# Second and final RMS norms: token statistic by one ones-matmul and a Ln/Exp root into SBUF, with the second modulation moved behind it

A Trainium2 kernel in raw Bass, reviewed for correctness before it was run.

## The reference

~~~python
import math
import jax, jax.numpy as jnp
from jax import lax
import numpy as np
D_MODEL = 2048
BATCH = 1
SEQ = 512
DEPTH = 1
GRID_W = 64
HEAD_DIM = 128
MIX_WIDTH = D_MODEL
NA_WIDTH = MIX_WIDTH // 2
DA_WIDTH = MIX_WIDTH - NA_WIDTH
NA_HEADS = NA_WIDTH // HEAD_DIM
DA_HEADS = DA_WIDTH // HEAD_DIM
DA_QK_DIM = HEAD_DIM // 2
NA_WIN_ROWS_MAX = 8
NA_WIN_COLS = 16
T5_BUCKETS = 32
T5_MAX_DIST = 128
D_FF = -(-8 * D_MODEL // (3 * 256)) * 256
Q_BLOCK = 128
EPS = 1e-6
PROJ_WIDTH = 3 * NA_WIDTH + 2 * DA_HEADS * 2 * DA_QK_DIM + DA_WIDTH
kernel_name = "hybrid_na_diffattn_adaln_block"
def rms_norm(x, g):
    xf = x.astype(jnp.float32)
    y = xf * lax.rsqrt(jnp.mean(xf * xf, axis=-1, keepdims=True) + EPS)
    return (y * g.astype(jnp.float32)).astype(x.dtype)
def neighbourhood_attention(q, k, v, rpb):
    B, S, H, dh = q.shape
    rows = S // GRID_W
    kr = min(NA_WIN_ROWS_MAX, rows)
    kc = NA_WIN_COLS
    qg = q.reshape(B, rows, GRID_W, H, dh)
    kg = k.reshape(B, rows, GRID_W, H, dh)
    vg = v.reshape(B, rows, GRID_W, H, dh)
    r = jnp.arange(rows)
    row_start = jnp.clip(r - kr // 2, 0, rows - kr)
    key_rows = row_start[:, None] + jnp.arange(kr)[None, :]
    k_band = kg[:, key_rows]
    v_band = vg[:, key_rows]
    cidx = jnp.arange(GRID_W)
    col_start = jnp.clip(cidx - kc // 2, 0, GRID_W - kc)
    in_win = (cidx[None, :] >= col_start[:, None]) & (cidx[None, :] < col_start[:, None] + kc)
    rel_r = key_rows - r[:, None] + NA_WIN_ROWS_MAX - 1
    rel_c = jnp.clip(cidx[None, :] - cidx[:, None], -(kc - 1), kc - 1) + NA_WIN_COLS - 1
    bias = rpb.astype(jnp.float32)[:, rel_r[:, None, :, None], rel_c[None, :, None, :]]
    s = jnp.einsum('brqhd,brjkhd->bhrqjk', qg, k_band).astype(jnp.float32) * (dh ** -0.5)
    s = s + bias[None]
    s = jnp.where(in_win[:, None, :], s, -jnp.inf)
    p = jax.nn.softmax(s.reshape(B, H, rows, GRID_W, kr * GRID_W), axis=-1)
    p = p.reshape(B, H, rows, GRID_W, kr, GRID_W).astype(v.dtype)
    o = jnp.einsum('bhrqjk,brjkhd->brqhd', p, v_band)
    return o.reshape(B, S, H * dh)
def t5_bucket(rel):
    nb = T5_BUCKETS // 2
    ret = jnp.where(rel > 0, nb, 0)
    n = jnp.abs(rel)
    max_exact = nb // 2
    nf = jnp.maximum(n, 1).astype(jnp.float32)
    large = max_exact + (jnp.log(nf / max_exact) / math.log(T5_MAX_DIST / max_exact)
                         * (nb - max_exact)).astype(jnp.int32)
    large = jnp.minimum(large, nb - 1)
    return ret + jnp.where(n < max_exact, n, large)
def differential_attention(q, k, v, t5_table, lam):
    B, S, H, _, dq = q.shape
    nblk = S // Q_BLOCK
    kpos = jnp.arange(S)
    q_blocks = jnp.moveaxis(q.reshape(B, nblk, Q_BLOCK, H, 2, dq), 1, 0)
    starts = jnp.arange(nblk) * Q_BLOCK
    table = t5_table.astype(jnp.float32)
    scale = dq ** -0.5
    def block_fn(args):
        qb, start = args
        qpos = start + jnp.arange(Q_BLOCK)
        bias = jnp.transpose(table[t5_bucket(kpos[None, :] - qpos[:, None])], (2, 0, 1))
        s = jnp.einsum('bqhmd,bkhmd->bhmqk', qb, k).astype(jnp.float32) * scale
        s = s + bias[None, :, None]
        p = jax.nn.softmax(s, axis=-1)
        a = (p[:, :, 0] - lam * p[:, :, 1]).astype(v.dtype)
        return jnp.einsum('bhqk,bkhd->bqhd', a, v)
    o = lax.map(block_fn, (q_blocks, starts))
    return jnp.moveaxis(o, 0, 1).reshape(B, S, H, v.shape[-1])
def setup_inputs(seed: int = 0) -> dict:
    key = jax.random.key(seed)
    ks = jax.random.split(key, 20)
    f32 = jnp.float32
    D = D_MODEL
    nrm = lambda k, shape, s: jax.random.normal(k, shape, f32) * s
    return {
        "x": nrm(ks[0], (BATCH, SEQ, D), 1.0),
        "c": nrm(ks[1], (BATCH, D), 1.0),
        "w_ada": nrm(ks[2], (DEPTH, D, 6 * D), 0.5 * D ** -0.5),
        "b_ada": nrm(ks[3], (DEPTH, 6 * D), 0.01),
        "norm1_g": 1.0 + nrm(ks[4], (DEPTH, D), 0.02),
        "w_in": nrm(ks[5], (DEPTH, D, PROJ_WIDTH), D ** -0.5),
        "na_rpb": nrm(ks[6], (DEPTH, NA_HEADS, 2 * NA_WIN_ROWS_MAX - 1, 2 * NA_WIN_COLS - 1), 0.5),
        "na_out_g": 1.0 + nrm(ks[7], (DEPTH, NA_WIDTH), 0.02),
        "da_lambda": nrm(ks[8], (DEPTH, 4, DA_QK_DIM), 0.1),
        "da_subln_g": 1.0 + nrm(ks[9], (DEPTH, HEAD_DIM), 0.02),
        "t5_table": nrm(ks[10], (T5_BUCKETS, DA_HEADS), 0.5),
        "w_out": nrm(ks[11], (DEPTH, MIX_WIDTH, D), MIX_WIDTH ** -0.5),
        "norm2_g": 1.0 + nrm(ks[12], (DEPTH, D), 0.02),
        "w_gate": nrm(ks[13], (DEPTH, D, D_FF), D ** -0.5),
        "w_up": nrm(ks[14], (DEPTH, D, D_FF), D ** -0.5),
        "w_down": nrm(ks[15], (DEPTH, D_FF, D), D_FF ** -0.5),
        "final_g": 1.0 + nrm(ks[16], (D,), 0.02),
    }
def reference(x, c, w_ada, b_ada, norm1_g, w_in, na_rpb, na_out_g, da_lambda, da_subln_g,
              t5_table, w_out, norm2_g, w_gate, w_up, w_down, final_g):
    B, S, D = x.shape
    cs = jax.nn.silu(c)
    o1 = NA_WIDTH
    o2 = o1 + NA_WIDTH
    o3 = o2 + NA_WIDTH
    o4 = o3 + DA_HEADS * 2 * DA_QK_DIM
    o5 = o4 + DA_HEADS * 2 * DA_QK_DIM
    for layer in range(DEPTH):
        mod = cs @ w_ada[layer] + b_ada[layer]
        sh1, sc1, g1, sh2, sc2, g2 = jnp.split(mod, 6, axis=-1)
        h = rms_norm(x, norm1_g[layer]) * (1 + sc1[:, None]) + sh1[:, None]
        proj = h @ w_in[layer]
        na_q = proj[..., :o1].reshape(B, S, NA_HEADS, HEAD_DIM)
        na_k = proj[..., o1:o2].reshape(B, S, NA_HEADS, HEAD_DIM)
        na_v = proj[..., o2:o3].reshape(B, S, NA_HEADS, HEAD_DIM)
        da_q = proj[..., o3:o4].reshape(B, S, DA_HEADS, 2, DA_QK_DIM)
        da_k = proj[..., o4:o5].reshape(B, S, DA_HEADS, 2, DA_QK_DIM)
        da_v = proj[..., o5:].reshape(B, S, DA_HEADS, HEAD_DIM)
        na_o = rms_norm(neighbourhood_attention(na_q, na_k, na_v, na_rpb[layer]), na_out_g[layer])
        lam_init = 0.8 - 0.6 * math.exp(-0.3 * layer)
        lp = da_lambda[layer].astype(jnp.float32)
        lam = jnp.exp(jnp.sum(lp[0] * lp[1])) - jnp.exp(jnp.sum(lp[2] * lp[3])) + lam_init
        da_o = differential_attention(da_q, da_k, da_v, t5_table, lam)
        da_o = (rms_norm(da_o, da_subln_g[layer]) * (1.0 - lam_init)).reshape(B, S, DA_WIDTH)
        mix = jnp.concatenate([na_o, da_o], axis=-1) @ w_out[layer]
        x = x + g1[:, None] * mix
        h2 = rms_norm(x, norm2_g[layer]) * (1 + sc2[:, None]) + sh2[:, None]
        ff = (jax.nn.silu(h2 @ w_gate[layer]) * (h2 @ w_up[layer])) @ w_down[layer]
        x = x + g2[:, None] * ff
    return rms_norm(x, final_g)
_drawn_inputs = setup_inputs
def setup_inputs(seed=0):
    import zlib
    import numpy as np
    out = dict(_drawn_inputs(seed))
    spreads = {}
    factors = {'b_ada': 3.978,
     'norm1_g': 8.0,
     'na_out_g': 8.0,
     'da_lambda': 5.745,
     'da_subln_g': 8.0,
     't5_table': 2.825,
     'norm2_g': 8.0,
     'final_g': 2.906}
    for name, (base, spread) in spreads.items():
        noise = np.random.default_rng([zlib.crc32(name.encode()), seed]).standard_normal(out[name].shape)
        drawn = base * np.exp(spread * noise) if base else spread * noise
        out[name] = __import__('jax').numpy.asarray(drawn.astype(out[name].dtype))
    for name, factor in factors.items():
        out[name] = (out[name] * factor).astype(out[name].dtype)
    return out
~~~

## The kernel before

This version passed the check below.

Parts that the change does not touch are left out, as marked.

~~~python
import math
from contextlib import ExitStack
import numpy as np
import concourse.bass as bass
from concourse import mybir
from concourse.alu_op_type import AluOpType as ALU
F32 = mybir.dt.float32
F32R = mybir.dt.float32r
ACT = mybir.ActivationFunctionType
AX = mybir.AxisListType
P = 128
D = 2048
S = 512
KT = D // P
QB = S // P
NH = 16
NAH = 8
GW = 64
WIN = 16
RR, RC = 15, 31
GR = S // GW
TC = GW // QB
SUB = 8
SW = SUB * GR
NSUB = GW // SUB
NA_FROM = (5, 3, 1, 0)
NA_WIDTH = (3, 4, 4, 3)
NA_SKIP = (0, 0, 0, SW)
FF = 5632
FT = FF // P
CH = 4
FC = FT // CH
HALF = KT // 2
PW = HALF * P
DK = (6, 5)
HS = S // 2
NPL = 4
FS = FT - NPL
NF = 7
CD = 2
FD = FT // CD
EPS = 1e-6
LAM_INIT = 0.8 - 0.6 * math.exp(-0.3 * 0)
BIG = 1e30
LAG = 1
BW = 2 * (NAH - 1) * GW
RAW_A, RAW_B = 6, 4
FIRST = 2
KA, KB = 8, 5
NK = KA + KB
# ... lines 51 to 53 left out
AO = 8
ADA = {"na4": (6, -6), "da4": (2, 48 - 2 * (NAH + 1)), "da6": (8, 56 - 8 * NK)}
ADA_O = 72
MIX_POOL = 12
# ... lines 58 to 61 left out
PAD = 64
SPLIT_NO = {"A11": 0, "A22": 2, "S3": 3, "S2": 4, "S1": 5, "A12": 6, "S4": 8}
FORM_SLOT = {"A11": 0, "A22": 1, "S2": 0, "S3": 3, "S1": 4, "A12": 1, "S4": 3}
FORM_RAW = {"A11": 0, "A22": 3, "S2": 3, "S3": 0, "S1": 2, "A12": 1, "S4": 1}
# ... lines 66 to 70 left out
def layer(nc, x, c, w_ada, b_ada, norm1_g, w_first, w_in, rpb, na_g, lam_p, sub_g, t5, w_out, norm2_g, w_gu, w_down,
          final_g, out):
    ctx = ExitStack()
    with ctx:
        def sb(name, cols, dt=F32, parts=P):
            return ctx.enter_context(nc.sbuf_tensor(name, [parts, cols], dt))
        def sem(name):
            return ctx.enter_context(nc.semaphore(name))
        def bank(name):
            return ctx.enter_context(nc.psum_tensor(name, [P, S], F32))
        h_at = (nc.sbuf_base + 31) // 32 * 32
        H = sb("H", 2 * KT * S, F32R)
        H_hi, H_lo = H[:, 0:KT * S], H[:, KT * S:2 * KT * S]
        x_at = (nc.sbuf_base + 31) // 32 * 32
        X = sb("X", KT * S)
# ... lines 86 to 110 left out
        LINE = 128
# ... lines 112 to 118 left out
        TW = HALF * HS
# ... lines 120 to 137 left out
        PT = [[split_att[:, S * (2 * i + w):S * (2 * i + w + 1)] for w in range(2)] for i in range(2)]
# ... lines 139 to 151 left out
        rpb_d = nc.dram_tensor("rpb_d", [2 * PAD + NAH * RR * RC], F32, kind="Internal")
        t5_d = nc.dram_tensor("t5_d", [NAH, 1024], F32, kind="Internal")
        f_d = nc.dram_tensor("f_d", [FT, P, S], F32, kind="Internal")
        keys_d = nc.dram_tensor("keys_d", [NK, P, S], F32, kind="Internal")
        PS = ctx.enter_context(nc.psum_tensor("PS", [P, 2 * S], F32))
# ... lines 157 to 172 left out
        key_stored = [sem(f"key_stored{i}") for i in range(4)]
        mod_dot, s1_made, xn_made = sem("mod_dot"), sem("s1_made"), sem("xn_made")
        b1_ready, sq_folded = sem("b1_ready"), sem("sq_folded")
        shift_ready, shift_hi, h_shifted = sem("shift_ready"), sem("shift_hi"), sem("h_shifted")
        c_in, x_in, par_in, xb_in = sem("c_in"), [sem(f"x_in{i}") for i in range(8)], sem("par_in"), \
            [sem(f"xb_in{i}") for i in range(4)]
        tab_in, tab_ready, tab_out = sem("tab_in"), sem("tab_ready"), sem("tab_out")
        const_ready, id_ready = sem("const_ready"), sem("id_ready")
        c_spread, cs_ready = sem("c_spread"), sem("cs_ready")
        sq_made, sq_summed = sem("sq_made"), sem("sq_summed")
        mod_ready, h_hi, h_ready = sem("mod_ready"), sem("h_hi"), sem("h_ready")
        lam_dot, lam_exp, lam_ready = sem("lam_dot"), sem("lam_exp"), sem("lam_ready")
        log_made, root_made, rstd_made = sem("log_made"), sem("root_made"), sem("rstd_made")
        stat_made = sem("stat_made")
        last_sq, last_added, diag_made, rstd_spread = sem("last_sq"), sem("last_added"), sem("diag_made"), sem("rstd_spread")
        q_high, k_high, v_high, t_high = sem("q_high"), sem("k_high"), sem("v_high"), sem("t_high")
        q_out, k_out, v_out = sem("q_out"), sem("k_out"), sem("v_out")
        scored, biased, exped = sem("scored"), sem("biased"), sem("exped")
        inv_made, lam_part, probs = sem("inv_made"), sem("lam_part"), sem("probs")
        turned, turned_out = sem("turned"), sem("turned_out")
        v_turned, v_ready = sem("v_turned"), sem("v_ready")
        weighed, o_out = sem("weighed"), sem("o_out")
        o_sq, o_sum, o_log, o_rstd = sem("o_sq"), sem("o_sum"), sem("o_log"), sem("o_rstd")
        bias_in, bias_step, na_in = sem("bias_in"), sem("bias_step"), sem("na_in")
        edge_zero, v_part = sem("edge_zero"), sem("v_part")
        acc_zero = sem("acc_zero")
        pool_sq, sq_added = sem("pool_sq"), sem("sq_added")
# ... lines 200 to 245 left out
        F_RUNS = ((0, 4), (4, 8), (8, 12), (12, 16), (16, 20), (20, 24), (24, 28),
# ... lines 247 to 260 left out
        SUM_PE = (5, 7, 9, 11, 13, 15)
        SUM_DVE = tuple(k for k in range(KT) if k not in SUM_PE)
        KEY_SLOTS = (0, 1, 4, 5)
        LATE_SLOTS = (2, 3, 0, 1)
# ... lines 265 to 273 left out
        PAIR_SRC = (0, 2, 1, 3)
# ... lines 275 to 480 left out
        def _(pe):
# ... lines 482 to 487 left out
            def piece(n, slot, bank, src_hi, src_lo, kts, last_k, between=()):
                pe.wait_ge(lo_done, n + 1)
                for j, k in enumerate(kts):
                    if j in between:
                        between[j]()
                    mm = tile(bank, w_parts(slot), j, src_hi, src_lo, k, k == 0, k == last_k)
                mm.then_inc(used, 1)
            def pair(n, banks, ready, between1=(), between2=()):
                for order, slots, n1, between in ((PAIR1, (0, 2), n, between1), (PAIR2, (1, 2), n + 2, between2)):
                    seen = set()
                    for i, (b, k) in enumerate(order):
# ... lines 499 to 506 left out
                        if k % HALF == HALF - 1:
                            mm.then_inc(used, 1)
            def half_kts(h):
                return range(HALF * h, HALF * h + HALF)
# ... lines 511 to 576 left out
            def weigh(a, k):
# ... lines 578 to 583 left out
                cols = slice(k * P, k * P + P)
                pe.matmul(Ob[:, :], V_hi[:, cols], hi, start=(k == 0), stop=False)
                pe.matmul(Ob[:, :], V_hi[:, cols], lo, start=False, stop=False)
                pe.matmul(Ob[:, :], V_lo[:, cols], hi, start=False, stop=(k == QB - 1)).then_inc(weighed, 1)
            def head_sum(a):
                pe.wait_ge(o_sq, a - (NAH - 1))
                pe.matmul(Mb[:, :], ones[:, :], sq[:, 0:S], start=True, stop=True).then_inc(o_sum, 1)
            def all_sum(n_added):
                pe.wait_ge(sq_added, n_added)
                pe.matmul(Mb[:, :], ones[:, :], sqacc[:, :], start=True, stop=True).then_inc(stat_made, 1)
            def head_piece(p, w, each, between=()):
                piece(piece_no(p, w, each), w % 2, Pb[(w // 2) % 2], H_hi, H_lo, half_kts(w % 2), KT - 1, between)
            def col_sum(n):
                pe.wait_ge(last_added, n)
                for q in range(QB):
                    mm = pe.matmul(Mb[:, q:q + 1], sqacc[:, q * P:q * P + P], ones[:, 0:1], start=True, stop=True)
                mm.then_inc(stat_made, 1)
                for q in range(QB):
                    pe.wait_ge(diag_made, 4 * n + (q - 3))
                    mm = pe.matmul(Mb[:, q * P:q * P + P], ones[:, :], sq[:, S + q * P:S + q * P + P], start=True, stop=True)
                mm.then_inc(rstd_spread, 1)
            def at_mid(f, *args):
                return {HALF // 2: lambda: f(*args)}
            def na_step4(p, a):
                scores(a, "na", 0)
                head_piece(p, 0, 4, {2: lambda: scores(a, "na", 1), 5: lambda: scores(a, "na", 2)})
                head_piece(p, 1, 4, {0: lambda: scores(a, "na", 3), 3: lambda: turn_v(a, "na")})
                pe.wait_ge(v_out, p)
                head_piece(p, 2, 4, {0: lambda: turn_na(a, 0), 3: lambda: turn_na(a, 1), 6: lambda: weigh_na(a, 0)})
                pe.wait_ge(q_out, p + 1)
                head_piece(p, 3, 4, {2: lambda: weigh_na(a, 1)})
            def da_step4(p, a, prev):
                scores(a, "da", 0)
# ... lines 617 to 625 left out
            def da_step6(p, a, prev=False, na_sum=False):
# ... lines 627 to 646 left out
                if na_sum:
                    pe.wait_ge(log_made, 2)
                    head_piece(p, 5, 6, {2: lambda: scores(p, "da", 0), 4: lambda: head_sum(a),
                                         7: lambda: scores(p, "da", 1)})
# ... lines 651 to 657 left out
            for k in SUM_PE:
                pe.wait_ge(sq_made, k + 1)
                pe.matmul(Mb[:, :], ones[:, :], sq1[k % 4], start=(k == SUM_PE[0]), stop=False).then_inc(sq_summed, 1)
            pe.wait_ge(sq_folded, len(SUM_DVE) - 1)
            pe.matmul(Mb[:, :], ones[:, :], rstd[:, :], start=False, stop=True).then_inc(sq_summed, 1)
            pe.wait_ge(id_ready, 2)
            pe.wait_ge(cs_ready, D // S)
            pe.wait_ge(log_made, 1)
            for k in range(KT):
                pe.wait_ge(lo_done, k + 1)
                pe.wait_ge(h_ready, k + 1)
                for b in range(KA):
                    mm = tile(key_banks[b], w_parts(k % 2), b, H_hi, H_lo, k, k == 0, k == KT - 1)
                mm.then_inc(used, 1)
            for j in range(KB):
                pe.wait_ge(key_out, j + 1 if j < 2 else KA + j - 1)
# ... lines 674 to 697 left out
                 {4: lambda: scores(last, "da", 2), 8: lambda: scores(last, "da", 3), 12: lambda: turn_v(last, "da"),
                  15: lambda: turn_probs(last, 0)},
                 {0: lambda: turn_probs(last, 1), 1: lambda: (weigh(last, 0), turn_probs(last, 2)),
                  3: lambda: (weigh(last, 1), turn_probs(last, 3)), 5: lambda: weigh(last, 2),
                  6: lambda: weigh(last, 3), 8: lambda: head_sum(last)})
            pe.wait_ge(turned_out, 4 * NH)
            with pe.Fori(1, KT // 2) as i:
                for b in range(2):
                    m = 2 * i + b
                    pe.wait_ge(x_new, m - 1)
                    for h in range(2):
                        piece(2 * m + (WO0 + h), h, Tb[b], H_hi, H_lo, half_kts(h), KT - 1)
            col_sum(1)
            pair(MLP0, Pb, lambda k: pe.wait_ge(mlp_ready, k + 1))
            with pe.Fori(1, NPL) as f:
                for g in range(2):
                    pe.wait_ge(f_made if g else gated, f)
                    for h in range(2):
                        piece(4 * f + (MLP0 + 2 * g + h), h, Pb[g], H_hi, H_lo, half_kts(h), KT - 1)
            def column(src, k0, c0, step):
                return [[a[:, (k0 + j) * step + c0:(k0 + j) * step + c0 + HS] for a in src[0:2]] for j in range(HALF)]
            Hs = (H_hi, H_lo)
            B11, B21, B22 = column(Hs, 0, 0, S), column(Hs, HALF, 0, S), column(Hs, HALF, HS, S)
            T1c, T2c, T3c, T4c = [column(t, 0, 0, HS) for t in (T1, T2, T3, T4)]
            def form(f, a, bank, rhs, start=True, reopen=False):
# ... lines 723 to 729 left out
                for j in range(HALF):
                    mm = pe.matmul(out[:, 0, :], wl[:, j // 2, (j % 2) * P:(j % 2) * P + P], rhs[j][0], start=False,
                                   stop=j == HALF - 1, skip_group_check=reopen)
                mm.then_inc(used, 1)
            def product_set(f, first=False):
                pe.wait_ge(gated, NPL) if first else pe.wait_ge(c11_made, nth(f) - 1)
# ... lines 736 to 758 left out
            def down_pair(c, i, banks, banks_free, f_wait=False, by_row=False):
                for q in range(8):
# ... lines 761 to 767 left out
                    for j in range(DK[p % 2]):
# ... lines 769 to 775 left out
                        mm = pe.matmul(banks[b][:, :], lo, xh, start=False, stop=(p == 3 and j == DK[1] - 1))
                    mm.then_inc(used, 1)
            def added(c, i):
                return lambda b: pe.wait_ge(x_new, 2 * i + (KT * (c + 1) - 3 + b))
            down_pair(0, 0, (Ob, Mb), lambda b: pe.wait_ge(u_made, 4 * FS - 3), f_wait=True)
            down_pair(0, 1, Tb, lambda b: pe.wait_ge(u_made, 4 * FS - 3))
            def two_pairs(c, j, f_wait=False, by_row=False):
                down_pair(c, 2 * j, Sb, added(c, 2 * j), f_wait)
                down_pair(c, 2 * j + 1, Tb, added(c, 2 * j + 1), by_row=by_row)
            with pe.Fori(1, HALF // 2) as j:
                two_pairs(0, j)
            two_pairs(1, 0, f_wait=True)
            with pe.Fori(1, HALF // 2 - 1) as j:
                two_pairs(1, j)
            two_pairs(1, HALF // 2 - 1, by_row=True)
            col_sum(2)
        @block.scalar
        def _(act):
            def split(n, slot, raw_slot, count, cols=PW, slot_free=2):
                act.wait_ge(raw_in[raw_slot], count)
                if slot_free:
                    act.wait_ge(used, n + (1 - slot_free))
                act.activation(w_parts(slot)[0][:, 0:cols], raw[:, raw_slot * PW:raw_slot * PW + cols],
                               ACT.Copy).then_inc(hi_done, 1)
            def split_head(p, w, each):
                split(piece_no(p, w, each), w % 2, w, landings(w, p))
            def exp(a, kind, q):
                maps = 1 if kind == "na" else 2
                for m in range(maps):
# ... lines 805 to 807 left out
                    act.activation(e, e, ACT.Exp, bias=nmax[:, t:t + 1], scale=-1.0, accum_out=rs[:, t:t + 1])\
                        .then_inc(exped, 1)
            def take_out(p, w, each, views, what, scale):
                act.wait_ge(used, piece_no(p, w, each) + 1)
                act.activation(*views, ACT.Copy, scale=scale).then_inc(what, 1)
            def take_q(p, each, kind):
                take_out(p, 1, each, q_views(kind, q_hi, Pb[0][:, :]), q_high, -q_scale(kind))
# ... lines 815 to 833 left out
            def take_v_high(a):
                act.wait_ge(v_turned, a + 1)
                act.activation(V_hi, Mb[:, :], ACT.Copy).then_inc(v_high, 1)
            def o_square(a):
                act.wait_ge(weighed, 4 * a + 4)
                act.activation(sq[:, 0:S], Ob[:, :], ACT.Square).then_inc(o_sq, 1)
            def inverse_root(width, log_sem, n, done):
                act.activation(root[:, :], Mb[:, :], ACT.Ln, bias=eps[:, 0:1], scale=1.0 / width).then_inc(log_sem, 1)
                act.wait_ge(log_sem, n)
                act.activation(rstd[:, :], root[:, :], ACT.Exp, scale=-0.5).then_inc(done, 1)
            def o_rooted(a):
                act.wait_ge(o_sum, a - (NAH - 1))
                inverse_root(P, o_log, a - (NAH - 1), o_rstd)
            def all_root(n, width):
                act.wait_ge(stat_made, n - 1) if n > 1 else act.wait_ge(sq_summed, len(SUM_PE) + 1)
                inverse_root(width, log_made, n, root_made)
            def col_root(n):
                act.activation(root_warm[:, :], eps[:, :], ACT.Sqrt)
                act.wait_ge(x_new, KT if n == 3 else KT * (CD + 1))
                act.activation(sq[:, 0:S], X[:, (KT - 1) * S:], ACT.Square).then_inc(last_sq, 1)
                if n == 3:
                    split_out(KT // 2, 2, 1, 3)
                act.wait_ge(stat_made, n - 1)
                act.activation(rs[:, 0:QB], Mb[:, 0:QB], ACT.Sqrt, bias=eps[:, 0:1], scale=1.0 / D).then_inc(root_made, 1)
            def take_key(p):
                act.wait_ge(key_in, 16 * p + 16)
                act.activation(k_hi, key_land, ACT.Copy).then_inc(k_high, 1)
            def na_step4(p, pkind, a):
                split_head(p, 1, 4)
                exp(a, "na", 0)
                exp(a, "na", 1)
                exp(a, "na", 2)
                split_head(p, 2, 4)
                exp(a, "na", 3)
                take_v_high(a)
                take_q(p, 4, pkind)
# ... lines 870 to 1017 left out
            last = NH - 1
            def split_out(i, j, slot=None, slot_free=2):
                if j == 4:
                    i, j = i + 1, 0
# ... lines 1022 to 1038 left out
                take_turned(last, k)
                if k == 1:
                    split_out(0, 3, 2, 2)
            split_out(0, 4, slot_free=4)
            o_square(last)
            o_rooted(last)
            act.wait_ge(o_out, NH)
            mix_high(KT - 1)
            with act.Fori(1, KT // 2) as i:
                for j in range(1, 5):
                    split_out(i, j)
            split_out(KT // 2, 1, 2, 0)
            col_root(3)
            for k in range(KT):
                act.wait_ge(t_made, k + 1)
                act.activation(H_hi[:, k * S:k * S + S], E0[k % 4], ACT.Identity, bias=mod[:, 3 * KT + k:3 * KT + k + 1])\
                    .then_inc(h2_hi, 1)
                if k == HALF + 1:
                    split_out(KT // 2, 3, 2)
            def split_gu(f, j, slot_free=2):
                split(MLP0 + 4 * f + j, j % 2, j, landings(j, f + GRP0), slot_free=slot_free)
            def t_high_half(u):
                for i, t in enumerate((T1, T3, T2, T4)):
                    act.wait_ge(t_step, 6 * u + 3 + i)
                    act.activation(t[0][:, u * HS:u * HS + HS], t[2][:, u * HS:u * HS + HS], ACT.Copy).then_inc(t_hi, 1)
# ... lines 1064 to 1070 left out
            split_gu(1, 0, 4)
            act.wait_ge(used, MLP0 + 3)
            act.activation(gate, Pb[0][:, :], ACT.Silu).then_inc(gated, 1)
            for f in range(1, NPL):
                for j in range(1, 4):
                    split_gu(f, j)
                    if 3 * f - 4 + j < HALF:
                        t_high_half(3 * f - 4 + j)
                act.wait_ge(used, MLP0 + 4 * f + 2)
                act.wait_ge(f_made, f)
                act.activation(gate, Pb[0][:, :], ACT.Silu).then_inc(gated, 1)
# ... lines 1082 to 1143 left out
                for q in range(1, end):
                    split_down(c, i, q, by_row)
            with act.Fori(2, HALF - 1) as i:
                down_pair(0, i)
            down_pair(0, HALF - 1)
            for q, ts in ((1, range(28, 34)), (2, ()), (3, range(34, 39)), (4, ()), (5, range(39, 44)), (6, ()), (7, ()),
                          (8, ())):
                split_down(1, 0, q)
                f_high(*ts)
            with act.Fori(1, HALF - 1) as i:
                down_pair(1, i)
            down_pair(1, HALF - 1, True, 8)
            col_root(4)
        @block.vector
        def _(dve):
            def split(n, slot, raw_slot, cols=PW):
                dve.wait_ge(hi_done, n + 1)
                hi, lo = w_parts(slot)
                dve.tensor_tensor(lo[:, 0:cols], raw[:, raw_slot * PW:raw_slot * PW + cols], hi[:, 0:cols].bitcast(F32),
                                  ALU.subtract).then_inc(lo_done, 1)
            def split_head(p, w, each):
                split(piece_no(p, w, each), w % 2, w)
            def dot(wt, acc, count_sem):
                half = acc % 2
                dve.tensor_tensor_reduce(wt, wt, csb[:, half * 1024:half * 1024 + 1024], 1.0, 0.0, ALU.mult, ALU.add,
                                         st[:, acc:acc + 1]).then_inc(count_sem, 1)
            def ada(p, form, v):
                u, _ = ada_of(p, form)
                if v == 0:
                    dve.wait_ge(kept, p)
                dve.wait_ge(ada_in[v % 2], 8 * u + 16 * (v // 2 + 1))
                dot(adar[:, (v % 2) * 1024:(v % 2) * 1024 + 1024], v, ada_dot)
# ... lines 1176 to 1199 left out
            def normalise(a, kind, q):
                t0 = score_no(a, kind)
                if kind == "na":
                    if q == 0:
                        dve.wait_ge(exped, t0 + 4)
                        dve.reciprocal(rr[:, 0:4], rs[:, 0:4]).then_inc(inv_made, 1)
                        dve.wait_ge(inv_made, a + 1)
                    e = na_scores(q)
                    dve.tensor_scalar(e, e, rr[:, q:q + 1], None, ALU.mult).then_inc(probs, 1)
                    return
                dve.wait_ge(exped, t0 + (2 * q + 2))
                dve.reciprocal(rr[:, 2 * q:2 * q + 2], rs[:, 2 * q:2 * q + 2]).then_inc(inv_made, 1)
                i0 = 4 * a - 3 * NAH
                dve.wait_ge(inv_made, i0 + (q + 1))
# ... lines 1214 to 1222 left out
            def take_v(a):
                dve.wait_ge(v_high, a + 1)
                dve.tensor_tensor(V_lo, Mb[:, :], V_hi.bitcast(F32), ALU.subtract).then_inc(v_ready, 1)
            def turned_low(a, k):
                dve.wait_ge(t_high, 4 * a + (k + 1))
# ... lines 1228 to 1233 left out
            def q_low(a, bank, kind):
# ... lines 1235 to 1237 left out
                else:
                    lo, q, hi = blocks(q_lo[:, :]), backwards(bank[:, :]), blocks(q_hi.bitcast(F32))
                dve.scalar_tensor_tensor(lo, q, -q_scale(kind), hi, ALU.mult, ALU.subtract).then_inc(q_out, 1)
            def k_low(a, src):
                dve.wait_ge(k_high, a + 1)
                dve.tensor_tensor(k_lo[:, :], src, k_hi.bitcast(F32), ALU.subtract).then_inc(k_out, 1)
            def take_o(a, kind):
                if kind == "na":
                    dve.wait_ge(weighed, 4 * a + 4)
                    dst = X[:, bass.ds(a * S, S)].rearrange("p (r c) -> p r c", r=GR)
                    dve.tensor_copy(dst, Ob[:, :].rearrange("p (c r) -> p r c", r=GR)[:, ::-1, ::-1]).then_inc(o_out, 1)
                    return
                dst = blocks(X[:, bass.ds(a * S, S)])
                dve.wait_ge(o_rstd, a - (NAH - 1))
                dve.scalar_tensor_tensor(dst, backwards(Ob[:, :]), gsub[:, 0:1], backwards(rstd[:, :]), ALU.mult, ALU.mult)\
                    .then_inc(o_out, 1)
            def col_rstd(n):
                dve.wait_ge(sq_added, NAH + (n - 2) * (KT - 1))
                dve.wait_ge(last_sq, n - 2)
                dve.tensor_tensor(sqacc[:, :], sqacc[:, :], sq[:, 0:S], ALU.add).then_inc(last_added, 1)
                if n == 3:
                    split(MLP0 + 2, 1, 2)
                dve.wait_ge(root_made, n)
                dve.reciprocal(rr[:, 0:QB], rs[:, 0:QB]).then_inc(rstd_made, 1)
                dve.wait_ge(rstd_made, n - 2)
                for q in range(QB):
                    dve.tensor_scalar(sq[:, S + q * P:S + q * P + P], ident[:, :], rr[:, q:q + 1], None, ALU.mult)\
                        .then_inc(diag_made, 1)
                dve.wait_ge(rstd_spread, n - 2)
            def all_rstd(n):
                dve.wait_ge(root_made, n)
            def keep(p, form):
                u, each = ada_of(p, form)
                dve.wait_ge(ada_dot, u + each)
                dve.tensor_copy(modp[:, bass.ds(u + 64, each)], st[:, 0:each]).then_inc(kept, 1)
            def na_step4(p, a, pkind):
                bias_scores(a, "na", 0)
                split_head(p, 1, 4)
                bias_scores(a, "na", 1)
                ada(p, "na4", 0)
                bias_scores(a, "na", 2)
# ... lines 1279 to 1512 left out
            turned_low(last, 3)
            dve.wait_ge(kept, heads_kept)
            add_mod(2 * KT, 3 * KT, 0)
            split(WO0 + 4, 0, 0)
# ... lines 1517 to 1526 left out
            def out_pair(i):
# ... lines 1528 to 1532 left out
                split(n + 1, 1, 1)
                dve.wait_ge(kept, i + (heads_kept - 1))
                ada_out(0)
                ada_out(1)
# ... lines 1537 to 1552 left out
                    ada_out(2)
                    split(n + 3, 1, 3)
                    ada_out(3)
                    ada_out(4)
                    ada_out(5)
                    split(n + 4, 0, 0)
                    ada_out(6)
                    ada_out(7)
                dve.wait_ge(first_dot, AO * i)
                dve.tensor_copy(modp[:, bass.ds(AO * i + (64 + ADA_O - AO), AO)], st[:, 0:AO]).then_inc(kept, 1)
                if final:
                    split(MLP0 + 1, 2, 1)
                    dve.wait_ge(kept, heads_kept + KT // 2 - 1)
                    add_mod(3 * KT, 6 * KT, 2)
                    dve.scalar_tensor_tensor(s2[:, :], mod[:, 4 * KT:5 * KT], 1.0, gn2[:, :], ALU.add, ALU.mult)\
                        .then_inc(mod_ready, 1)
                    dve.wait_ge(mod_ready, 5)
                update_x(2 * i + 1, Tb[1], 2 * KT, n + 4)
            out_pair(1)
            with dve.Fori(2, KT // 2 - 1) as i:
                out_pair(i)
            out_pair(KT // 2 - 1)
            col_rstd(3)
            def scaled(k):
                if k >= 4:
                    dve.wait_ge(mlp_ready, k - 3)
                dve.scalar_tensor_tensor(E0[k % 4], X[:, k * S:k * S + S], s2[:, k:k + 1], Mb[:, :],
                                         ALU.mult, ALU.mult).then_inc(t_made, 1)
            def h2_low(k):
                dve.wait_ge(h2_hi, k + 1)
                dve.scalar_tensor_tensor(H_lo[:, k * S:k * S + S], E0[k % 4], mod[:, 3 * KT + k:3 * KT + k + 1],
                                         H_hi[:, k * S:k * S + S].bitcast(F32), ALU.add, ALU.subtract)\
                    .then_inc(mlp_ready, 1)
            scaled(0)
            scaled(1)
            for k in range(KT):
                if k + 2 < KT:
                    scaled(k + 2)
                h2_low(k)
# ... lines 1592 to 1595 left out
            def make_t(u):
                s0 = 6 * u
                half = slice(u * HS, u * HS + HS)
                for i, (dst, k) in enumerate(((Ea, u), (Eb, u + HALF))):
                    at = slice(k * S, k * S + S)
                    dve.tensor_tensor(dst, H_hi[:, at].bitcast(F32), H_lo[:, at].bitcast(F32), ALU.add).then_inc(t_step, 1)
                b11, b12, b21, b22 = Ea[:, 0:HS], Ea[:, HS:S], Eb[:, 0:HS], Eb[:, HS:S]
                dve.wait_ge(t_step, s0 + 1)
# ... lines 1604 to 1606 left out
                dve.wait_ge(t_step, s0 + 3)
                dve.tensor_tensor(T2[2][:, half], b22, T1[2][:, half], ALU.add).then_inc(t_step, 1)
                dve.wait_ge(t_step, s0 + 5)
                dve.tensor_tensor(T4[2][:, half], T2[2][:, half], b21, ALU.subtract).then_inc(t_step, 1)
# ... lines 1611 to 1619 left out
            def add_raw(dst, a, b):
                dve.tensor_tensor(raw_part(dst), raw_part(a), raw_part(b), ALU.add).then_inc(summed, 1)
            split_gu(1, 0)
            dve.wait_ge(gated, 1)
            dve.wait_ge(used, MLP0 + 4)
            dve.tensor_tensor(ftile, gate, Pb[1][:, :], ALU.mult).then_inc(f_made, 1)
            for f in range(1, NPL):
                for j in range(1, 4):
# ... lines 1628 to 1634 left out
                dve.wait_ge(gated, f + 1)
                dve.wait_ge(used, MLP0 + 4 * f + 4)
                dve.wait_ge(f_stored, 16 * f)
                dve.tensor_tensor(ftile, gate, Pb[1][:, :], ALU.mult).then_inc(f_made, 1)
            def halves(ap):
                return ap.rearrange("p (w c) -> p w c", w=2)
# ... lines 1641 to 1644 left out
            def u_2_fold(f):
                dve.wait_ge(u_made, 4 * f - (4 * NPL - 1))
                dve.tensor_tensor(u2, p1s[:, 0:HS], p1s[:, HS:S], ALU.add).then_inc(u_made, 1)
            def u_3a(f):
                dve.wait_ge(used, form_no(f, 4))
# ... lines 1650 to 1663 left out
            def c_11(f):
                dve.wait_ge(b_kept, nth(f))
                dve.tensor_tensor(gate_a, gate_a, Pb[0][:, 0:HS], ALU.add).then_inc(c11_made, 1)
            def c_12a(f):
                dve.wait_ge(used, form_no(f, 7))
                dve.wait_ge(u_made, 4 * f - (4 * NPL - 4))
                dve.tensor_tensor(gate_b, Sb[0][:, 0:HS], u2, ALU.subtract).then_inc(c12_made, 1)
            def c_12b(f):
                dve.wait_ge(c12_made, 2 * f - (2 * NPL - 1))
                dve.tensor_tensor(gate_b, gate_b, Sb[0][:, HS:S], ALU.add).then_inc(c12_made, 1)
            def f_product(f):
                dve.wait_ge(silu_made, nth(f))
                dve.wait_ge(c2_made, 2 * f - (2 * NPL - 2))
                dve.tensor_tensor(ftile, ftile, gate, ALU.mult).then_inc(f_made, 1)
            def sum_3(f):
                dve.wait_ge(raw_in[2], landings(2, f + GRP0))
# ... lines 1680 to 1769 left out
            for q, ts in ((1, range(28, 34)), (2, ()), (3, range(34, 39)), (4, ()), (5, range(39, 44)), (6, ()), (7, ()),
                          (8, ())):
                split_down(1, 0, q)
                f_low(*ts)
            for b in range(2):
                add_down(1, 0, b, Sb)
            down_pair(1, 1, Tb)
            with dve.Fori(1, HALF // 2 - 1) as j:
                down_pair(1, 2 * j, Sb)
                down_pair(1, 2 * j + 1, Tb)
            down_pair(1, HALF - 2, Sb)
            down_pair(1, HALF - 1, Tb, True)
            col_rstd(4)
            for k in range(KT):
                xk = X[:, k * S:k * S + S]
                dve.scalar_tensor_tensor(xk, xk, gfin[:, k:k + 1], Mb[:, :], ALU.mult, ALU.mult).then_inc(y_made, 1)
        @block.gpsimd
        def _(pool):
            small = raw[0:NAH, 2 * PW:3 * PW]
            rpb_rows = raw[0:NAH, 3 * PW:3 * PW + RR * RC]
            t5_cols = raw[0:NAH, 3 * PW + S:3 * PW + S + 32]
            zeros = raw[0:1, 3 * PW + S + 32:3 * PW + S + 32 + PAD]
            pool.dma_start(rpb_rows, rpb).then_inc(tab_in, 16)
            pool.dma_start(t5_cols, t5).then_inc(tab_in, 16)
            pool.memset(small[0:NAH, :], 0.0).then_inc(tab_ready, 1)
            pool.memset(zeros, 0.0).then_inc(tab_ready, 1)
            pool.memset(ident[:, :], 0.0).then_inc(id_ready, 1)
            pool.memset(sqacc[:, :], 0.0).then_inc(acc_zero, 1)
            pool.wait_ge(tab_in, 32)
            pool.tensor_scalar(rpb_rows, rpb_rows, -1.0, None, ALU.mult).then_inc(tab_ready, 1)
            pool.tensor_scalar(t5_cols, t5_cols, -1.0, None, ALU.mult).then_inc(tab_ready, 1)
            pool.wait_ge(tab_ready, 4)
            starts = bucket_starts()
            for t in range(16):
                lo, hi = starts[t], starts[t + 1]
                behind = small[0:NAH, S - hi:S - lo]
                pool.tensor_scalar(behind, behind, t5_cols[:, t:t + 1], None, ALU.add).then_inc(tab_ready, 1)
                if t:
                    ahead = small[0:NAH, S - 1 + lo:S - 1 + hi]
                    pool.tensor_scalar(ahead, ahead, t5_cols[:, 16 + t:17 + t], None, ALU.add).then_inc(tab_ready, 1)
            pool.wait_ge(tab_ready, 35)
            pool.dma_start(t5_d.ap(), small[0:NAH, 0:1024]).then_inc(tab_out, 16)
# ... lines 1812 to 1837 left out
            def da_bias(a):
                src = bass.AP(t5_d, 0, [[1024, NAH], [1, P], [1, BW]])
                pool.dma_start(bias, src[bass.ds(a - NAH, 1)].rearrange("a p u -> (a p) u")).then_inc(bias_in, 16)
            def add_square(k, n):
                xk = X[:, bass.ds(k * S, S)]
                pool.tensor_tensor(sq[:, S:2 * S], xk, xk, ALU.mult).then_inc(pool_sq, 1)
                pool.wait_ge(pool_sq, n + 1)
                pool.tensor_tensor(sqacc[:, :], sqacc[:, :], sq[:, S:2 * S], ALU.add).then_inc(sq_added, 1)
                pool.wait_ge(sq_added, n + 1)
            pool.wait_ge(id_ready, 2)
# ... lines 1848 to 1860 left out
            with pool.Fori(NAH + 1, NH) as a:
                pool.wait_ge(biased, 8 * a - 4 * NAH)
                da_bias(a)
            pool.wait_ge(stat_made, 1)
            pool.memset(sqacc[:, :], 0.0).then_inc(acc_zero, 1)
            for k in range(MIX_POOL):
                pool.wait_ge(mix_hi, k + 1)
# ... lines 1868 to 1900 left out
def kernel(x, c, w_ada, b_ada, norm1_g, w_in, na_rpb, na_out_g, da_lambda, da_subln_g, t5_table, w_out, norm2_g,
# ... lines 1902 to 1931 left out
    for name, a in arrays.items():
        a = np.ascontiguousarray(a)
        ins["in_" + name] = a
        args.append(nc.dram_tensor("in_" + name, a.shape, mybir.dt.from_np(a.dtype), kind="ExternalInput").ap())
    args.append(nc.dram_tensor("out_0", (P, KT * S), F32, kind="ExternalOutput").ap())
# ... lines 1937 to 1941 left out
~~~

## The change

The second and the final RMS norms used to sum squares into PSUM columns, take a square root and reciprocal, build diagonal tiles and spread them over all partitions with four more matmuls. The new code sums and spreads in one matmul with the all-ones matrix, then has the scalar engine compute `exp(-0.5*ln(mean+eps))` straight into `rstd`, reusing `inverse_root` from the earlier norms. The vector engine reads `rstd` from SBUF instead of `Mb`. The work that finishes the second modulation vectors moves out of the last output pair and fills the vector engine's wait for the root.

~~~diff
--- before.py
+++ after.py
@@ -181,11 +181,11 @@
         c_spread, cs_ready = sem("c_spread"), sem("cs_ready")
         sq_made, sq_summed = sem("sq_made"), sem("sq_summed")
         mod_ready, h_hi, h_ready = sem("mod_ready"), sem("h_hi"), sem("h_ready")
         lam_dot, lam_exp, lam_ready = sem("lam_dot"), sem("lam_exp"), sem("lam_ready")
-        log_made, root_made, rstd_made = sem("log_made"), sem("root_made"), sem("rstd_made")
+        log_made, root_made = sem("log_made"), sem("root_made")
         stat_made = sem("stat_made")
-        last_sq, last_added, diag_made, rstd_spread = sem("last_sq"), sem("last_added"), sem("diag_made"), sem("rstd_spread")
+        last_sq, last_added = sem("last_sq"), sem("last_added")
         q_high, k_high, v_high, t_high = sem("q_high"), sem("k_high"), sem("v_high"), sem("t_high")
         q_out, k_out, v_out = sem("q_out"), sem("k_out"), sem("v_out")
         scored, biased, exped = sem("scored"), sem("biased"), sem("exped")
         inv_made, lam_part, probs = sem("inv_made"), sem("lam_part"), sem("probs")
@@ -592,17 +592,11 @@
                 pe.wait_ge(sq_added, n_added)
                 pe.matmul(Mb[:, :], ones[:, :], sqacc[:, :], start=True, stop=True).then_inc(stat_made, 1)
             def head_piece(p, w, each, between=()):
                 piece(piece_no(p, w, each), w % 2, Pb[(w // 2) % 2], H_hi, H_lo, half_kts(w % 2), KT - 1, between)
-            def col_sum(n):
+            def token_sum(n):
                 pe.wait_ge(last_added, n)
-                for q in range(QB):
-                    mm = pe.matmul(Mb[:, q:q + 1], sqacc[:, q * P:q * P + P], ones[:, 0:1], start=True, stop=True)
-                mm.then_inc(stat_made, 1)
-                for q in range(QB):
-                    pe.wait_ge(diag_made, 4 * n + (q - 3))
-                    mm = pe.matmul(Mb[:, q * P:q * P + P], ones[:, :], sq[:, S + q * P:S + q * P + P], start=True, stop=True)
-                mm.then_inc(rstd_spread, 1)
+                pe.matmul(Mb[:, :], ones[:, :], sqacc[:, :], start=True, stop=True).then_inc(stat_made, 1)
             def at_mid(f, *args):
                 return {HALF // 2: lambda: f(*args)}
             def na_step4(p, a):
                 scores(a, "na", 0)
@@ -706,9 +700,9 @@
                     m = 2 * i + b
                     pe.wait_ge(x_new, m - 1)
                     for h in range(2):
                         piece(2 * m + (WO0 + h), h, Tb[b], H_hi, H_lo, half_kts(h), KT - 1)
-            col_sum(1)
+            token_sum(1)
             pair(MLP0, Pb, lambda k: pe.wait_ge(mlp_ready, k + 1))
             with pe.Fori(1, NPL) as f:
                 for g in range(2):
                     pe.wait_ge(f_made if g else gated, f)
@@ -787,9 +781,9 @@
             two_pairs(1, 0, f_wait=True)
             with pe.Fori(1, HALF // 2 - 1) as j:
                 two_pairs(1, j)
             two_pairs(1, HALF // 2 - 1, by_row=True)
-            col_sum(2)
+            token_sum(2)
         @block.scalar
         def _(act):
             def split(n, slot, raw_slot, count, cols=PW, slot_free=2):
                 act.wait_ge(raw_in[raw_slot], count)
@@ -846,16 +840,15 @@
                 inverse_root(P, o_log, a - (NAH - 1), o_rstd)
             def all_root(n, width):
                 act.wait_ge(stat_made, n - 1) if n > 1 else act.wait_ge(sq_summed, len(SUM_PE) + 1)
                 inverse_root(width, log_made, n, root_made)
-            def col_root(n):
-                act.activation(root_warm[:, :], eps[:, :], ACT.Sqrt)
+            def token_root(n):
                 act.wait_ge(x_new, KT if n == 3 else KT * (CD + 1))
                 act.activation(sq[:, 0:S], X[:, (KT - 1) * S:], ACT.Square).then_inc(last_sq, 1)
                 if n == 3:
                     split_out(KT // 2, 2, 1, 3)
                 act.wait_ge(stat_made, n - 1)
-                act.activation(rs[:, 0:QB], Mb[:, 0:QB], ACT.Sqrt, bias=eps[:, 0:1], scale=1.0 / D).then_inc(root_made, 1)
+                inverse_root(D, log_made, n, root_made)
             def take_key(p):
                 act.wait_ge(key_in, 16 * p + 16)
                 act.activation(k_hi, key_land, ACT.Copy).then_inc(k_high, 1)
             def na_step4(p, pkind, a):
@@ -1047,9 +1040,9 @@
             with act.Fori(1, KT // 2) as i:
                 for j in range(1, 5):
                     split_out(i, j)
             split_out(KT // 2, 1, 2, 0)
-            col_root(3)
+            token_root(3)
             for k in range(KT):
                 act.wait_ge(t_made, k + 1)
                 act.activation(H_hi[:, k * S:k * S + S], E0[k % 4], ACT.Identity, bias=mod[:, 3 * KT + k:3 * KT + k + 1])\
                     .then_inc(h2_hi, 1)
@@ -1152,9 +1145,10 @@
                 f_high(*ts)
             with act.Fori(1, HALF - 1) as i:
                 down_pair(1, i)
             down_pair(1, HALF - 1, True, 8)
-            col_root(4)
+            act.activation(root_warm[:, :], eps[:, :], ACT.Ln)
+            token_root(4)
         @block.vector
         def _(dve):
             def split(n, slot, raw_slot, cols=PW):
                 dve.wait_ge(hi_done, n + 1)
@@ -1250,21 +1244,15 @@
                 dst = blocks(X[:, bass.ds(a * S, S)])
                 dve.wait_ge(o_rstd, a - (NAH - 1))
                 dve.scalar_tensor_tensor(dst, backwards(Ob[:, :]), gsub[:, 0:1], backwards(rstd[:, :]), ALU.mult, ALU.mult)\
                     .then_inc(o_out, 1)
-            def col_rstd(n):
+            def token_rstd(n, between=None):
                 dve.wait_ge(sq_added, NAH + (n - 2) * (KT - 1))
                 dve.wait_ge(last_sq, n - 2)
                 dve.tensor_tensor(sqacc[:, :], sqacc[:, :], sq[:, 0:S], ALU.add).then_inc(last_added, 1)
-                if n == 3:
-                    split(MLP0 + 2, 1, 2)
+                if between:
+                    between()
                 dve.wait_ge(root_made, n)
-                dve.reciprocal(rr[:, 0:QB], rs[:, 0:QB]).then_inc(rstd_made, 1)
-                dve.wait_ge(rstd_made, n - 2)
-                for q in range(QB):
-                    dve.tensor_scalar(sq[:, S + q * P:S + q * P + P], ident[:, :], rr[:, q:q + 1], None, ALU.mult)\
-                        .then_inc(diag_made, 1)
-                dve.wait_ge(rstd_spread, n - 2)
             def all_rstd(n):
                 dve.wait_ge(root_made, n)
             def keep(p, form):
                 u, each = ada_of(p, form)
@@ -1561,23 +1549,25 @@
                 dve.wait_ge(first_dot, AO * i)
                 dve.tensor_copy(modp[:, bass.ds(AO * i + (64 + ADA_O - AO), AO)], st[:, 0:AO]).then_inc(kept, 1)
                 if final:
                     split(MLP0 + 1, 2, 1)
-                    dve.wait_ge(kept, heads_kept + KT // 2 - 1)
-                    add_mod(3 * KT, 6 * KT, 2)
-                    dve.scalar_tensor_tensor(s2[:, :], mod[:, 4 * KT:5 * KT], 1.0, gn2[:, :], ALU.add, ALU.mult)\
-                        .then_inc(mod_ready, 1)
-                    dve.wait_ge(mod_ready, 5)
                 update_x(2 * i + 1, Tb[1], 2 * KT, n + 4)
             out_pair(1)
             with dve.Fori(2, KT // 2 - 1) as i:
                 out_pair(i)
             out_pair(KT // 2 - 1)
-            col_rstd(3)
+            def modulation():
+                dve.wait_ge(kept, heads_kept + KT // 2 - 1)
+                add_mod(3 * KT, 6 * KT, 2)
+                dve.scalar_tensor_tensor(s2[:, :], mod[:, 4 * KT:5 * KT], 1.0, gn2[:, :], ALU.add, ALU.mult)\
+                    .then_inc(mod_ready, 1)
+                split(MLP0 + 2, 1, 2)
+                dve.wait_ge(mod_ready, 5)
+            token_rstd(3, modulation)
             def scaled(k):
                 if k >= 4:
                     dve.wait_ge(mlp_ready, k - 3)
-                dve.scalar_tensor_tensor(E0[k % 4], X[:, k * S:k * S + S], s2[:, k:k + 1], Mb[:, :],
+                dve.scalar_tensor_tensor(E0[k % 4], X[:, k * S:k * S + S], s2[:, k:k + 1], rstd[:, :],
                                          ALU.mult, ALU.mult).then_inc(t_made, 1)
             def h2_low(k):
                 dve.wait_ge(h2_hi, k + 1)
                 dve.scalar_tensor_tensor(H_lo[:, k * S:k * S + S], E0[k % 4], mod[:, 3 * KT + k:3 * KT + k + 1],
@@ -1778,12 +1768,12 @@
                 down_pair(1, 2 * j, Sb)
                 down_pair(1, 2 * j + 1, Tb)
             down_pair(1, HALF - 2, Sb)
             down_pair(1, HALF - 1, Tb, True)
-            col_rstd(4)
+            token_rstd(4)
             for k in range(KT):
                 xk = X[:, k * S:k * S + S]
-                dve.scalar_tensor_tensor(xk, xk, gfin[:, k:k + 1], Mb[:, :], ALU.mult, ALU.mult).then_inc(y_made, 1)
+                dve.scalar_tensor_tensor(xk, xk, gfin[:, k:k + 1], rstd[:, :], ALU.mult, ALU.mult).then_inc(y_made, 1)
         @block.gpsimd
         def _(pool):
             small = raw[0:NAH, 2 * PW:3 * PW]
             rpb_rows = raw[0:NAH, 3 * PW:3 * PW + RR * RC]
~~~

## The check

The check is the build for the chip, then a run in the instruction-level simulator with its race detector on. The run must end, and the outputs must be finite and agree with the reference within bounds. The ways it can end:

A. it passes
B. a data race: two accesses to the same memory (SBUF, PSUM or DRAM) that nothing orders, a PSUM bank conflict among them
C. a semaphore race: a wait that different increments can meet, or an increment or clear that is not ordered with a wait and can change what the wait sees
D. deadlock or hang: instructions wait on each other for ever, whether the build finds the cycle, the simulator stops, or the run times out
E. NaN or inf turns up in an output or on the way
F. wrong values: finite, but they differ from the reference by more than the check allows
G. a read of memory that was never written or still holds another tile's data, or an access out of bounds
H. the build refuses the kernel: no space, an operand or instruction that the hardware rules do not allow, or a check of the builder such as low-precision accumulation
I. the chip stops the program with an error

## The review, before the run

**Semaphore counts.**
- `stat_made`: `all_sum` gives 1, `token_sum(1)` gives 2 and `token_sum(2)` gives 3. `act.wait_ge(stat_made, n - 1)` asks for 2 and 3.
- `log_made`: the two `all_root` calls leave it at 2, so `inverse_root(D, log_made, n, root_made)` with n = 3 and 4 waits for exactly its own Ln. The tensor engine's waits are for 1 and 2 only, and the new increments come from the same engine later.
- `root_made`: Exp now gives the third and fourth increments that Sqrt gave before. `dve.wait_ge(root_made, n)` matches.
- `last_sq` and `last_added` keep one increment per call, against waits of 1 and 2.
- `rstd_made`, `diag_made` and `rstd_spread` lose every use shown. A use in the omitted lines would be a name error.

**`Mb`.** `token_sum(1)` overwrites what `o_rooted(last)` read. The chain is `o_out` to ACT, `last_sq` to DVE, then `last_added` to PE. After the Ln read, PE cannot pass `mlp_ready`, which DVE raises only after `root_made` 3, so later writes to `Mb` are ordered. Before `token_sum(2)`, the down sums were read by DVE ahead of `last_added`. The output is one full bank with `start=True, stop=True`, in the same operand form as `all_sum`.

**`sqacc` and `sq`.** DVE adds the last square after `sq_added` and `last_sq`. PE reads after `last_added`. The `stat_made` increment still follows the last read of `sqacc`, so a Pool reset that waits on it stays ordered. The upper half of `sq` loses its diagonal writer and its PE reader.

**`root` and `rstd`.** This deserves the least trust, because the allocations are omitted and both tiles are now live in phases where they used to be idle.
- At n = 3, ACT writes them after `x_new` reaches KT and after it saw `o_out` = NH, so the last head's reads are done.
- The out-phase `ada` dots precede the last `x_new` in DVE order, with `first_dot` waited.
- Weight slot 2 is already filled by `split_out(0, 3, 2, 2)` before `o_rooted(last)` writes both tiles, so that slot cannot share their memory.
- `E0`, apparently an attention score tile, would have to be separate from `rstd` already if the heads overlap as they seem to. `H` was written in the first norm while `rstd` was still in use.
- Buffers laid over them for the later MLP products are touched after `scaled` has finished. ACT waits for every `t_made`.
- At n = 4, ACT waits for `x_new` = 48, behind every down product. DVE's old reads of `rstd` are covered by `t_made`, so the rewrite is ordered.
- Ln to Exp through `root` has the explicit `log_made` wait.

**Moved modulation.** `update_x` for the last column uses `mod` from 2*KT, which `add_mod(2 * KT, 3 * KT, 0)` prepared earlier. The moved block writes 3*KT to 6*KT and `s2`. `scaled` reads `s2` after `dve.wait_ge(mod_ready, 5)`. ACT reads `mod[:, 3*KT+k]` after `t_made`, so the bias is ready.

**Deadlock.** Inside `modulation`, the `kept` wait is met by earlier DVE copies (seven pairs). `split(MLP0 + 2, 1, 2)` needs ACT's `split_out(KT // 2, 2, 1, 3)`, which ACT issues before it waits on `stat_made`. PE needs only `last_added`, already raised. No cycle appears.

**Operands and numerics.** `scaled` and the final multiply take two SBUF tensors starting at partition 0 and a `[P, 1]` scalar, a legal form that `h2_low` already uses. The mean of squares plus eps is positive, and Ln/Exp served the first norm within bounds. The ones-matmul puts each token's sum on all partitions, the layout the old diagonal spread produced. The Ln warm-up writes the same `root_warm` at the same final point as the old Sqrt.

Chances: A 0.89, B 0.04, C 0.01, D 0.02, E 0.005, F 0.02, G 0.005, H 0.01, I 0.00.

Forecast: A

## The result

The version passed the check. It also gave the right result on a Trainium2 chip.

## Why

One simulator run with the race detector passed, and a Trainium2 run gave the right result. The printed lines account for this as follows.

**The statistic.** `sqacc` holds features on partitions and tokens on columns. `pe.matmul(Mb[:, :], ones[:, :], sqacc[:, :], start=True, stop=True)` therefore puts each token's sum on all 128 partitions. That is the layout the diagonal tiles used to produce, in the form `all_sum` already had. The sum is read as `[P, S]` and divided by `D`, which covers all 16 column blocks folded into `sqacc`.

**Ln before Exp.** `inverse_root` writes `root`, waits with `act.wait_ge(log_sem, n)`, then reads `root`. The two `all_root` calls bring `log_made` to 2, so n = 3 and n = 4 each wait for their own Ln. Passing `n - 2` would have made the wait true at once. Exp could then have read the previous `root` (not run).

**Who reads `rstd`.** In these two norms ACT writes it, the Exp increments `root_made`, and DVE reads it only after `dve.wait_ge(root_made, n)`. `root_made` counts 3 and 4 as before, because Exp takes over the increment the Sqrt gave. For the rewrite at n = 4, ACT has already passed `act.wait_ge(t_made, k + 1)` for k up to 15, so every `scaled` read is over.

**`Mb` after the sum.** Its last reader is now ACT instead of DVE. PE's next block opens with `pair(MLP0, Pb, lambda k: pe.wait_ge(mlp_ready, k + 1))`. DVE raises `mlp_ready` only after `root_made` 3, which follows the completed Ln read. Later writes to `Mb`, such as `down_pair(0, 0, (Ob, Mb), ...)`, come behind that.

**The moved modulation.** It ends with `dve.wait_ge(mod_ready, 5)` before `scaled(0)` reads `s2`. Dropping that wait would leave a write and a read on one engine unordered. The Trainium skill's VectorE page reports stale values for such a read when the two instructions are consecutive, and none in its tests with one Vector instruction between them. Here the subtraction of `split(MLP0 + 2, 1, 2)` stands between, so that measurement does not show that a stale read would follow, but no semaphore would order the pair. The last `update_x` does not need the moved vectors: it uses `mod` from `2 * KT`, which `add_mod(2 * KT, 3 * KT, 0)` made before the output pairs. The wait on `kept` asks for seven more copies than `heads_kept`, and `out_pair` for i = 1 to 7 gives seven. ACT's biases at `mod[:, 3 * KT + k]` are read after `t_made`, so also after the block.

**No cycle.** DVE raises `last_added` before it calls `between()`. The split in `modulation` needs `hi_done` from `split_out(KT // 2, 2, 1, 3)`, which ACT issues before `act.wait_ge(stat_made, n - 1)`. PE needs only `last_added`. Had ACT waited on `stat_made` first, nothing would have locked, since PE would still have had `last_added`. Had DVE alone changed, calling `between()` before adding the last square, nothing would have locked either. Both changes together would lock: DVE would wait for the split's `hi_done`, and ACT for `stat_made`, which needs DVE's `last_added` (none of these was run). The weight pieces keep their order: `split(MLP0 + 1, 2, 1)` stands in the final `out_pair` and `split(MLP0 + 2, 1, 2)` after it.

**Numerics.** The argument of Ln is a mean of squares plus `eps`, hence positive. The warm-up `act.activation(root_warm[:, :], eps[:, :], ACT.Ln)` also takes a positive input.

**Not settled.** The allocation of `root`, `rstd`, `E0` and the later MLP tiles is left out. That `rstd` shares no live bytes with them rests on the run. How far the error moved, and whether the change saves time, is not shown.

## On a chip

The Trainium skill's ScalarE page gives Exp a budget of 400 ULP and a measured worst error of 165 ULP in [1,2). Here the chip run gave the right result, which shows only that the error was small enough for this input.

## The review in hindsight

The forecast A was right. The deciding steps were the counts: "so `inverse_root(D, log_made, n, root_made)` with n = 3 and 4 waits for exactly its own Ln", and the deadlock paragraph's remark that PE "needs only `last_added`, already raised". Following `Mb` through `mlp_ready` closed the change of last reader from DVE to ACT.

The place it trusted least, the memory under `root` and `rstd`, was argued partly from guesses, such as "`E0`, apparently an attention score tile". The printed lines cannot prove that separation. The review marked the doubt and gave a race a small chance, which is fair. It reasoned from where earlier code had already used both tiles, and that is the best the printed lines allow.

One point could have been firmer: it never stated why the moved `mod_ready` wait is needed at all, namely that `scaled` reads `s2` on the engine that wrote it.

## What to carry to other kernels

When a result moves from PSUM to a shared SBUF tile, list the new reader and writer of both places and find the wait that orders each next write. When a helper with a counting semaphore is reused, add up the increments of all earlier calls and check that the new wait value cannot already be met. When work is moved into an engine's wait for another engine, check that its readers still come after its closing wait, and that what it waits for does not depend on anything this engine gives only after the work.
